# A change to a kernel

A Trainium2 kernel in raw Bass. Each change is traced through the code before it is run; then its result is given, and at the end why.

## The inputs

From the reference program:

~~~python
D_MODEL = 1024
BATCH = 1
SEQ = 256
DEPTH = 2
CTX_LEN = 256
GRID_W = 64
NORM_EPS = 1e-6
N_BRANCHES = 3
GLA_HEADS = 4
GLA_DK = D_MODEL // (2 * GLA_HEADS)
GLA_DV = D_MODEL // GLA_HEADS
GLA_QK = GLA_HEADS * GLA_DK
GLA_V = GLA_HEADS * GLA_DV
GLA_RANK = 16
GLA_TEMP = 16.0
GLA_CHUNK = 64
HEAD_DIM = 128
ATT_Q_HEADS = D_MODEL // HEAD_DIM
ATT_KV_HEADS = ATT_Q_HEADS // 4
ATT_GROUP = ATT_Q_HEADS // ATT_KV_HEADS
ATT_Q = ATT_Q_HEADS * HEAD_DIM
ATT_KV = ATT_KV_HEADS * HEAD_DIM
ROPE_THETA = 10000.0
Q_BLOCK = 128
LRU_WIDTH = D_MODEL
LRU_BLOCKS = 8
LRU_BW = LRU_WIDTH // LRU_BLOCKS
LRU_C = 8.0
LRU_CONV = 4
LRU_CONV_LEFT = 2
D_FF = 2816
FFN_CONV = 3
FFN_CONV_LEFT = 1
IN_SPLITS = (GLA_QK, GLA_QK, GLA_V, GLA_V, GLA_RANK, GLA_RANK,
             ATT_Q, ATT_KV, ATT_KV, LRU_WIDTH, LRU_WIDTH, N_BRANCHES * D_MODEL)
D_IN = 2 * GLA_QK + 2 * GLA_V + 2 * GLA_RANK + ATT_Q + 2 * ATT_KV + 2 * LRU_WIDTH + N_BRANCHES * D_MODEL
~~~

The reference program's inputs, by name, type and shape:

~~~text
x: float32 [1, 256, 1024]
c: float32 [1, 1024]
ctx: float32 [1, 256, 1024]
c_ctx: float32 [1024]
w_ada: float32 [2, 1024, 6144]
b_ada: float32 [2, 6144]
norm_gains: float32 [2, 4, 1024]
w_in: float32 [2, 1024, 9760]
gla_w_decay: float32 [2, 2, 16, 512]
gla_b_decay: float32 [2, 2, 512]
gla_norm_g: float32 [2, 1024]
att_q_norm_g: float32 [2, 128]
att_k_norm_g: float32 [2, 128]
lru_conv_w: float32 [2, 4, 1024]
lru_conv_b: float32 [2, 1024]
lru_w_gates: float32 [2, 2, 2, 8, 128, 128]
lru_b_gates: float32 [2, 2, 2, 1024]
lru_lambda: float32 [2, 2, 1024]
w_branch: float32 [2, 3, 1024, 1024]
w_out: float32 [2, 1024, 1024]
ffn_w_up: float32 [2, 1024, 5632]
ffn_conv_w: float32 [2, 3, 5632]
ffn_conv_b: float32 [2, 5632]
ffn_w_down: float32 [2, 2816, 1024]
~~~

## The kernel

This version passes the check below. Parts that the changes do not touch are left out, as marked.

~~~python
from contextlib import ExitStack
import numpy as np
import concourse.bass as bass
from concourse import mybir
F32 = mybir.dt.float32
F32R = mybir.dt.float32r
I32 = mybir.dt.int32
ALU = mybir.AluOpType
ACT = mybir.ActivationFunctionType
AX_X = mybir.AxisListType.X
P = 128
D_MODEL, SEQ, CTX, DEPTH, GRID_W = 1024, 256, 256, 2, 64
TOK = CTX + SEQ
KT = D_MODEL // P
EPS = 1e-6
HEADS, DK, DV, RANK, TEMP, CHUNK = 4, 128, 256, 16, 16.0, 64
NCH = TOK // CHUNK
AQ, AKV, HD = 8, 2, 128
BLOCKS = 8
D_FF = 2816
FT = D_FF // P
UK, UC = 4, 256
RAW = 4
ADA_RING = 2
GLA_QK_PAIRS, GLA_V_PAIRS, R_PAIRS = 4, 4, 4
ATT_Q_PAIRS = 4
DOWN_UNITS = -(-FT // UK)
DOWN_LAST = FT - UK * (DOWN_UNITS - 1)
SPLIT_UNITS = 2 * (GLA_QK_PAIRS + GLA_V_PAIRS + R_PAIRS + 8 + ATT_Q_PAIRS + 2 + 8 + 4 + 4 + 8 + 4 + FT) + 4 * DOWN_UNITS
AK, AC = 2, 512
ADA_SUM = KT // AK
ADA_UNITS = 6 * D_MODEL // AC * ADA_SUM
ADA_FIRST = 16
ADA_STAGES = [(0, "r"), (0, "br0"), (0, "aq"), (0, "lx"), (0, "y"), (0, "br2"), (0, "out"), (0, "down")]
PCOLS = {}
# ... lines 36 to 40 left out
NPAR = _at
CONSTS, READY = 20, 3
class Chain:
    def __init__(self, eng, sem):
        self.eng, self.sem, self.base, self.k, self.i, self.stride = eng, sem, 0, 0, None, 0
    def link(self, ins):
        ins.then_inc(self.sem, 1)
        self.k += 1
        at = self.base + self.k
        self.eng.wait_ge(self.sem, at if self.i is None else self.i * self.stride + at)
    def enter(self, i, stride):
        self.base, self.k, self.i, self.stride = self.base + self.k, 0, i, stride
    def leave(self, times):
        assert self.k == self.stride, (self.k, self.stride)
        self.base, self.k, self.i = self.base + times * self.stride, 0, None
def build(nc, xt, cvec, weights, w_ada, w_gate, w_lr, w_dec, params, rope, out):
    with ExitStack() as ctx:
        def sb(name, shape, dt=F32):
            return ctx.enter_context(nc.sbuf_tensor(name, shape, dt))
        def sem(name):
            return ctx.enter_context(nc.semaphore(name))
        ident = sb("ident", [P, P])
        ones = sb("ones", [P, P])
        swap = sb("swap", [P, P])
        cs = sb("cs", [P, 2, SEQ])
        scanmask = sb("scanmask", [P, NCH, CHUNK])
        keep = sb("keep", [P, 2, P])
        par = sb("par", [P, DEPTH, NPAR])
        cin = sb("cin", [P, KT, 2])
        csil = sb("csil", [P, KT, 2])
        mod = sb("mod", [P, DEPTH, 6 * KT, 2])
        gmod = sb("gmod", [P, 4, KT, 2])
        hbias = sb("hbias", [P, 32])
        sp = sb("sp", [P, 3, 16])
        wdec = sb("wdec", [2 * RANK, 2, HEADS * DK])
        wdh = sb("wdh", [2 * RANK, 2, DK])
        rstd = sb("rstd", [P, TOK])
        g_end = sb("g_end", [P, 2, NCH])
        one, eps = sb("one", [P, 1]), sb("eps", [P, 1])
        mx = sb("mx", [P, 4, 2])
        nb = sb("nb", [P, 4, 2])
        sums = sb("sums", [P, 4, 2])
        rsum = sb("rsum", [P, 4, 2])
        SLOT = 4 * TOK
        base = -(-nc.sbuf_base // 64) * 64
        slots = (nc.sbuf_usable_end - base) // SLOT
        ctx.enter_context(nc.sbuf_tensor("arena", [P, slots * TOK], F32, align_bytes=64))
        def at(name, slot, shape, dt=F32, extra=0):
            size = 4 * int(np.prod(shape[1:]))
            assert slot * SLOT + extra + size <= slots * SLOT, (name, slot, size, slots)
            return nc.alloc_sbuf_tensor_at(name, shape, dt, offset=base + slot * SLOT + extra)
        def tiles(name, slot, n, dt=F32):
            return at(name, slot, [P, n, TOK], dt)
        X, H, WR, WS, PL = 0, 8, 24, 32, 40
        M = 44
        B = M + 8
        A = B + 16
        T = A + 16
        x = tiles("x", X, KT)
        hh, hl = tiles("hh", H, KT, F32R), tiles("hl", H + KT, KT, F32R)
        wraw = [at(f"wraw{i}", WR + 2 * i, [P, UK, UC]) for i in range(RAW)]
        whi = [at(f"whi{i}", WS + 2 * i, [P, UK, UC], F32R) for i in range(2)]
        wlo = [at(f"wlo{i}", WS + 4 + 2 * i, [P, UK, UC], F32R) for i in range(2)]
        wada = [at(f"wada{i}", PL + 2 * i, [P, AK, AC]) for i in range(ADA_RING)]
        mixed = tiles("mixed", M, KT)
        bh, bl = tiles("bh", B, KT, F32R), tiles("bl", B + KT, KT, F32R)
        ada_first = [at(f"ada_first{i}", s_, [P, ADA_SUM, AK, AC]) for i, s_ in enumerate((M, A, A + 8, T))]
        ada_sum = at("ada_sum", T + 8, [P, 2, AC])
        wgate = [at(f"wgate{i}", T + 8 + i, [P, 4, P]) for i in range(2)]
        ada_sum_first = at("ada_sum_first", B + 8, [P, 2, AC])
        sq, nt = tiles("sq", B, KT), tiles("nt", B + KT, KT)
        gqk = at("gqk", A, [P, HEADS, 2, TOK])
        gv = at("gv", A + 8, [P, TOK // P, HEADS * DV])
        go = at("go", T + 0, [P, 2, TOK])
        gl_l = tiles("gl_l", B, 2)
        gl_m = tiles("gl_m", B + 2, 2)
        gl_c = tiles("gl_c", B + 4, 2)
        gl_ep = tiles("gl_ep", B + 6, 2)
        gl_ki = tiles("gl_ki", B + 8, 2)
        gl_ke = tiles("gl_ke", B + 10, 2)
        gl_qd = tiles("gl_qd", B + 12, 2)
        lr = at("lr", B + 14, [2 * RANK, TOK])
        state = at("state", M, [P, 2, NCH, DV])
        attm = tiles("attm", T + 2, 2)
        vh = at("vh", T + 4, [P, TOK // P, DV])
        keT = at("keT", T + 6, [P, 2, TOK // P, P])
        gstat = tiles("gstat", T + 8, 1)
        lrw = at("lrw", B, [P, KT, 2 * RANK])
        lrh = at("lrh", B + 2, [P, KT, P], F32R)
        lrl = at("lrl", B + 4, [P, KT, P], F32R)
        ev = [tiles(f"ev{i}", T + 4 * i, 2) for i in range(2)]
        evp = [tiles(f"evp{i}", T + 2 + 4 * i, 2) for i in range(2)]
# ... lines 133 to 149 left out
        ps = ctx.enter_context(nc.psum_tensor("ps", [P, 8, 512], F32))
        PAIR = [ps[:, 0:2], ps[:, 2:4]]
        KEEP = keep[:].bitcast(I32)
        MOD = [mod[:, l] for l in range(DEPTH)]
        s_in, s_par = sem("x_loaded"), sem("params_loaded")
        s_const, s_ready = sem("pool_consts_made"), sem("vector_consts_made")
        raw_full = [sem(f"raw_full{i}") for i in range(RAW)]
        wada_full = [sem(f"wada_full{i}") for i in range(ADA_RING)]
        s_hi, s_lo, s_used = sem("w_hi_made"), sem("w_lo_made"), sem("w_unit_used")
        gate_full = [sem(f"gate_weights{i}_full") for i in range(2)]
        ada_full = [sem(f"ada_first_full{i}") for i in range(4)]
        wada_used = sem("ada_unit_used")
        s_asum = sem("first_ada_sums_made")
        s_red, s_ada = sem("ada_columns_done"), sem("ada_columns_taken")
        taken = [sem("pair0_taken"), sem("pair1_taken")]
        s_csil, s_mod = sem("cond_silu_made"), sem("mod_made")
        s_sq, s_stat, s_rstd = sem("squares_made"), sem("stat_done"), sem("rstd_made")
        s_nt, s_hhi, s_h = sem("scaled_made"), sem("h_hi_made"), sem("h_made")
        s_x = sem("x_updated")
        s_sp, s_c4 = sem("softplus_parts_made"), sem("softplus_made")
        s_lrw, s_wdec = sem("lr_weights_loaded"), sem("decay_weights_loaded")
        s_lrz, s_lrh, s_lrl = sem("lr_pad_zeroed"), sem("lr_hi_made"), sem("lr_lo_made")
        s_lrp, s_lr = sem("lr_done"), sem("lr_copied")
        s_wdz = sem("decay_weights_zeroed")
        s_wdh, s_vh, s_gz, s_ga, s_gl = sem("head_decay_weights_copied"), sem("head_values_copied"), sem("decay_logits_done"), sem("abs_made"), sem("ln_made")
        s_gc, s_ge, s_go = sem("cum_made"), sem("decay_exps_made"), sem("decayed_qk_made")
# ... lines 176 to 190 left out
        def pcol(l, name):
            a, b = PCOLS[name]
            return par[:, l, a:b]
        def c0_of(l):
            return 0 if l < DEPTH - 1 else CTX
        def segs_of(c0):
            return [s for s in range(2) if (s + 1) * CTX > c0]
# ... lines 198 to 201 left out
        order = [(l, n) for l in range(DEPTH) for n, _, _ in stages]
# ... lines 203 to 207 left out
        assert u == DEPTH * SPLIT_UNITS and all(v % 4 == 0 for v in first_unit.values())
        def ada_before(l, name):
            return sum(ADA_SUM * pairs_of[n] // 2 for k, n in order[:order.index((l, name))] if (k, n) in ADA_STAGES)
        def takes_before(l, name):
            return 1 + sum(pairs_of[n] // 2 for k, n in order[:order.index((l, name))] if (k, n) in ADA_STAGES)
        ADA_TAKES = takes_before(1, "gqk")
        def gla_turns(eng, chain, stride, turn):
            turn(0, False, True)
            with eng.Fori(0, HEADS - 2) as i:
                if chain:
                    chain.enter(i, stride)
                turn(i + 1, True, True)
                if chain:
                    chain.leave(HEADS - 2)
            turn(HEADS - 1, True, False)
        def att_turns(eng, chain, stride, turn):
            with eng.Fori(0, AQ // 2 - 1) as i:
                if chain:
                    chain.enter(i, stride)
                turn(i, False)
                if chain:
                    chain.leave(AQ // 2 - 1)
            turn(AQ // 2 - 1, True)
        def att_item(i, k, n0, ng):
            return i * (2 * ng) + (n0 + k + 1), i + (k // (2 * ng) + AQ // AKV * (k // ng % 2)), k // ng % 2
        def ds(first, n):
            return slice(first, first + n) if isinstance(first, int) else bass.ds(first, n)
        def before(group, l, name):
            n = order.index((l, name))
            return sum(pairs_of[s] // (2 if s[:2] == "br" else 1) for _, s in order[:n] if s in group)
        PRODUCTS = ("r", "y", "br2", "up")
        CENTRES = ("lx", "up")
        def wait_taken(eng, l, name):
            n = (first_pair[l, name] + pairs_of[name]) // 2
            for j in range(2):
                eng.wait_ge(taken[j], n + 1)
        CHUNK_ORDER = [list(range(NCH)), [3, 2, 1, 0, 7, 6, 5, 4]]
        KV_BANK = (2, 6)
        HSCALE = HD ** -0.5
        def att_items(l):
            return 16 * l, len(segs_of(c0_of(l)))
        @block.sync
        def _(sp_):
            def load_ada(i, r):
                sp_.wait_ge(wada_used, i * ADA_SUM + (ADA_FIRST // 2 + r - 1))
                sp_.dma_start(wada[r % 2][:], w_ada[i * ADA_SUM + (ADA_FIRST + r)]).then_inc(wada_full[r % 2], 16)
            def load_stage(l, name):
                n, last = 2 * units_of[name], (l, name) == order[-1]
                last_ada = (l, name) == ADA_STAGES[-1]
                turns, u0, a0 = pairs_of[name] // 2, first_unit[l, name], ada_before(l, name)
                if name == "br1":
                    sp_.wait_ge(s_on, 1 + HEADS * (l + 1))
                    sp_.wait_ge(s_ada, takes_before(l, name))
                def turn(i, final):
                    for o in range(n):
                        s = o % RAW
                        if not (final and last and o >= n - RAW):
                            sp_.wait_ge(s_lo, i * n + (u0 + o + 1))
                            sp_.dma_start(wraw[s][:], weights[i * n + (u0 + RAW + o)]).then_inc(raw_full[s], 16)
                        if name == "br1" and o % 2 == 0:
                            k = o // 2
                            sp_.wait_ge(s_lz, i * 4 + (2 * BLOCKS * l + 2 * k + 2))
                            sp_.dma_start(wgate[k][:], w_gate[i * 2 + (BLOCKS * l + k)]).then_inc(gate_full[k], 16)
                        if (l, name) in ADA_STAGES:
                            for u in {1: (2,), 2: (3,), 3: () if final else (4, 5)}.get(o, ()):
                                load_ada(i, a0 + u)
# ... lines 274 to 283 left out
            for r in range(2):
                sp_.dma_start(wada[r][:], w_ada[ADA_FIRST + r]).then_inc(wada_full[r], 16)
            for l, name in order:
                load_stage(l, name)
# ... lines 288 to 291 left out
        def _(pool):
            pool.dma_start(par[:], params).then_inc(s_par, 16)
            pool.dma_start(cin[:], cvec).then_inc(s_par, 16)
            pool.dma_start(cs[:], rope).then_inc(s_par, 16)
            nc.gpsimd.memset(ident[:], 0.0).then_inc(s_const, 1)
            nc.gpsimd.memset(swap[:], 0.0).then_inc(s_const, 1)
            nc.gpsimd.memset(keep[:], 1.0).then_inc(s_const, 1)
            made = 3
            def select(v, op, fill, base, pattern, mult):
                nonlocal made
                pool.wait_ge(s_const, made)
                nc.gpsimd.affine_select(out=v, in_=v, compare_op=op, fill=fill, base=base, pattern=pattern,
                                        channel_multiplier=mult).then_inc(s_const, 1)
                made += 1
# ... lines 306 to 350 left out
        def _(act):
            chain = Chain(act, s_c_act)
            link = chain.link
            A_ = nc.scalar.activation
            def hi(b4, off):
                act.wait_ge(raw_full[off % RAW], b4 * 16 + (16 * (off // RAW) + 16))
                act.wait_ge(s_used, b4 * 4 + (off - 1))
                A_(whi[off % 2][:], wraw[off % RAW][:], ACT.Copy).then_inc(s_hi, 1)
            def pairs(l, name, evac, beside=None):
                m, last = units_of[name], (l, name) == order[-1]
                b, turns = first_unit[l, name] // 4, pairs_of[name] // 2
                def turn(i, b4, final):
                    for j in range(2):
                        for o in range(2 + m * j, m * (j + 1) + 2):
                            if not (final and o >= 2 * m):
                                hi(b4, o)
                            if beside:
                                beside(i, o - 2)
                        act.wait_ge(s_used, b4 * 4 + m * (j + 1))
                        evac(i, j)
                with act.Fori(0, turns - last) as i:
                    turn(i, i * (m // 2) + b, False)
                if last:
                    turn(turns - 1, b + (turns - 1) * (m // 2), True)
            def norm_stats(n, src, ready, c0):
                for j in range(4):
                    ready(2 * j + 2)
                    A_(sq[:, 2 * j:2 * j + 2, c0:], src[:, 2 * j:2 * j + 2, c0:], ACT.Square).then_inc(s_sq, 1)
                act.wait_ge(s_stat, n + 1)
                link(A_(rstd[:, c0:], ps[:, 6, c0:], ACT.Ln, scale=1.0 / D_MODEL, bias=eps[:]))
                A_(rstd[:, c0:], rstd[:, c0:], ACT.Exp, scale=-0.5).then_inc(s_rstd, 1)
            def make_h(l, n, shift, segs):
                for k in range(KT):
                    act.wait_ge(s_nt, KT * n + k + 1)
                    for s in segs:
                        c = slice(s * CTX, (s + 1) * CTX)
                        ins = A_(hh[:, k, c], nt[:, k, c], ACT.Identity, bias=MOD[l][:, 8 * shift + k, s:s + 1])
                    ins.then_inc(s_hhi, 1)
            for u in range(1, ADA_FIRST, 2):
                act.dma_start(ada_first[u // 4][:, u % 4], w_ada[u]).then_inc(ada_full[u // 4], 16)
            act.wait_ge(s_par, 48)
            act.wait_ge(s_ready, READY)
            A_(csil[:], cin[:], ACT.Silu).then_inc(s_csil, 1)
            act.wait_ge(s_in, 16)
            for l in range(DEPTH):
# ... lines 396 to 401 left out
                A_(sp[:, 1], pcol(l, "lam"), ACT.Relu, scale=-1.0).then_inc(s_sp, 1)
                norm_stats(4 * l, x, (lambda k: act.wait_ge(s_x, KT * (2 * l - 1) + k)) if l else (lambda k: None), 0)
                act.wait_ge(s_mod, l + 1)
                make_h(l, 2 * l, 0, (0, 1))
# ... lines 406 to 409 left out
                def copy_gqk(i, j):
                    A_(gqk[:, i * 2 + j, 0, c0:], PAIR[j][:, 0, c0:], ACT.Copy)
                    A_(gqk[:, i * 2 + j, 1, :], PAIR[j][:, 1, :], ACT.Copy).then_inc(taken[j], 1)
                def copy_gv(i, j):
                    A_(gv[:, :, bass.ds(i * 512 + 256 * j, 256)], PAIR[j].rearrange("p a (b c) -> p (a b) c", c=256),
                       ACT.Copy).then_inc(taken[j], 1)
# ... lines 416 to 435 left out
                def gla_squares(h):
                    act.wait_ge(s_o, h + (HEADS * l + 1))
                    A_(go[:, :, c0:], ps[:, 4:6, c0:], ACT.Square).then_inc(s_osq, 1)
                def gla_rstd(h):
                    act.wait_ge(s_ostat, h + (HEADS * l + 1))
                    act.wait_ge(s_on, h + (HEADS * l + 1))
                    link(A_(gstat[:, 0, c0:], ps[:, 6, c0:], ACT.Ln, scale=1.0 / DV, bias=eps[:]))
                    A_(gstat[:, 0, c0:], gstat[:, 0, c0:], ACT.Exp, scale=-0.5).then_inc(s_orstd, 1)
                def gla_turn(h, prev, nxt):
                    if prev:
                        gla_squares(h - 1)
                    act.wait_ge(s_keT, h + (HEADS * l + 1))
                    A_(keT[:].rearrange("p d t k -> p d (t k)"), ps[:, 2:4], ACT.Copy).then_inc(s_keTc, 1)
                    if prev:
                        gla_rstd(h - 1)
                    if nxt:
                        gla_prepare(h + 1)
# ... lines 453 to 456 left out
                def product(name, func):
                    n0 = before(PRODUCTS, l, name)
                    def evac(i, j):
                        act.wait_ge(s_evp, i * 2 + (n0 + j - 1)) if n0 + j - 1 > 0 else None
                        A_(ev[j][:, :, c0:], PAIR[j][:, :, c0:], func).then_inc(taken[j], 1)
                        act.wait_ge(s_evp, i * 2 + (n0 + j + 1))
                        A_(bh[:, bass.ds(i * 4 + 2 * j, 2), c0:], evp[j][:, :, c0:], ACT.Copy).then_inc(s_evh, 1)
                    return evac
                def gate(name):
                    def evac(i, j):
                        if j == 0:
                            act.wait_ge(taken[1], i + (first_pair[l, name] // 2 + 1))
                            A_(ev[0][:, :, c0:], PAIR[0][:, :, c0:], ACT.Tanh, scale=0.5).then_inc(taken[0], 1)
                        elif name == "br2":
                            act.wait_ge(s_evp, i + (before(PRODUCTS, l, name) + 1))
                            A_(mh[:, bass.ds(i * 2, 2), c0:], mixed[:, bass.ds(i * 2, 2), c0:], ACT.Copy, scale=0.5)\
                                .then_inc(s_evh, 1)
                    return evac
                pairs(l, "r", product("r", ACT.Silu))
                pairs(l, "br0", gate("br0"))
                def copy_aq(i, j):
                    A_(aqk[:, bass.ds(i * 4 + 2 * j, 2), c0:], PAIR[j][:, :, c0:], ACT.Copy).then_inc(taken[j], 1)
                def copy_akv(i, j):
                    if j == 0:
                        A_(aqk[:, AQ:], PAIR[0], ACT.Copy).then_inc(taken[0], 1)
                    else:
                        A_(av[:], PAIR[1].rearrange("p a (b c) -> p (a b) c", c=256), ACT.Copy).then_inc(taken[1], 1)
# ... lines 484 to 487 left out
                def att_squares(i, t, c):
                    for j in range(2):
                        act.wait_ge(s_asd, i * 2 + (t0 + t + j + 1))
                        A_(asq[j][:, 0, c:], aqk[:, i * 2 + (t + j), c:], ACT.Square).then_inc(s_asq, 1)
# ... lines 492 to 502 left out
                def exps(i, k):
                    g, b, (n, _, _) = segs[k % ng], k % 2, att_item(i, k, n0, ng)
                    act.wait_ge(s_nb, n)
                    for t in range(2):
                        ins = A_(prob[b][:, t, 0:(g + 1) * CTX], PAIR[b][:, t, 0:(g + 1) * CTX], ACT.Exp,
                                 scale=HSCALE, bias=nb[:, b, t:t + 1], accum_out=sums[:, b, t:t + 1])
                    ins.then_inc(s_ex, 1)
                def att_turn(i, last):
                    for k in range(2 * ng):
                        g, b, (n, head, _) = segs[k % ng], k % 2, att_item(i, k, n0, ng)
                        act.wait_ge(s_pt, n)
                        A_(probT[b][:, 0:2 * g + 2], ps[:, 4:6].rearrange("p a (b c) -> p (a b) c", c=SEQ)[:, 0:2 * g + 2],
                           ACT.Copy).then_inc(s_ptc, 1)
                        if not (last and k + 2 >= 2 * ng):
                            exps(i, k + 2)
                        act.wait_ge(s_av, n)
                        A_(bh[:, head, g * CTX:(g + 1) * CTX], ps[:, 6 + b, 0:SEQ], ACT.Copy).then_inc(s_ahi, 1)
# ... lines 520 to 522 left out
                def centre(name, dst, w, bias, c, tile):
                    def evac(i, j):
                        for f in range(2):
                            ins = A_(dst(i, j, f)[:, c:], PAIR[j][:, f, c:], ACT.Identity,
                                     scale=pcol(l, w)[:, bass.ds(tile(i, j, f), 1)],
                                     bias=pcol(l, bias)[:, bass.ds(tile(i, j, f), 1)] if w != "cw" else
                                     pcol(l, bias)[:, bass.ds(i * 4 + (2 * j + f), 1)])
                        ins.then_inc(s_eva, 1)
                    return evac
# ... lines 532 to 558 left out
                def copy_out(i, j):
                    A_(mixed[:, bass.ds(i * 4 + 2 * j, 2), c0:], PAIR[j][:, :, c0:], ACT.Copy).then_inc(taken[j], 1)
                pairs(l, "out", copy_out)
                def taken_tiles(name):
                    q0 = (first_pair[l, name]) // 2
                    return lambda k: act.wait_ge(taken[(k // 2 - 1) % 2], q0 + (k // 2 - 1) // 2 + 2)
# ... lines 565 to 568 left out
                def up(i, j):
                    for f in range(2):
                        t = i * 4 + (2 * j + f)
                        ins = A_(fa[j][:, f, c0:], PAIR[j][:, f, c0:], ACT.Identity,
                                 scale=pcol(l, "fw")[:, bass.ds(t + 2 * FT, 1)], bias=pcol(l, "fb")[:, bass.ds(t, 1)])
                    ins.then_inc(s_eva, 1)
                    act.wait_ge(taken[j], i + (first_pair[l, "up"] // 2 + 2))
                    A_(fs[j][:, 0, c0:], fa[j][:, 0, c0:], ACT.Silu).then_inc(s_fs, 1)
                    act.wait_ge(s_evp, i * 2 + (n_p + j + 1))
                    A_(fh[:, i * 2 + j, c0:], fa[j][:, 1, c0:], ACT.Copy).then_inc(s_evh, 1)
                pairs(l, "up", up)
                def copy_down(i, j):
                    A_(y2[:, bass.ds(i * 4 + 2 * j, 2), c0:] if not isinstance(i, int) else
                       y2[:, i * 4 + 2 * j:i * 4 + 2 * j + 2, c0:], PAIR[j][:, :, c0:], ACT.Copy).then_inc(taken[j], 1)
                pairs(l, "down", copy_down)
                norm_stats(4 * l + 3, y2, taken_tiles("down"), c0)
        @block.vector
        def _(dve):
            chain = Chain(dve, s_c_dve)
            link = chain.link
            V = nc.vector
            def lo(b4, off):
                dve.wait_ge(s_hi, b4 * 4 + (off + 1))
                V.tensor_tensor(wlo[off % 2][:], wraw[off % RAW][:], whi[off % 2][:].bitcast(F32), ALU.subtract)\
                    .then_inc(s_lo, 1)
            def pairs(l, name, evac, stride=0, beside=None):
                m, last = units_of[name], (l, name) == order[-1]
                b, turns = first_unit[l, name] // 4, pairs_of[name] // 2
                stride += ADA_SUM if (l, name) in ADA_STAGES else 0
                def turn(i, b4, final):
                    for j in range(2):
                        for o in range(2 + m * j, m * (j + 1) + 2):
                            if (l, name) in ADA_STAGES:
                                for u in {2: (0,), 3: (1,), 4: (2, 3)}.get(o, ()):
                                    ada_unit(l, name, i, u)
                            if not (final and o >= 2 * m):
                                lo(b4, o)
                            if beside:
                                beside(i, o - 2)
                        if j and (l, name) in ADA_STAGES:
                            take_mod(l, name, i)
                        if evac:
                            evac(i, j)
                with dve.Fori(0, turns - last) as i:
                    chain.enter(i, stride)
                    turn(i, i * (m // 2) + b, False)
                    chain.leave(turns - last)
                if last:
                    turn(turns - 1, b + (turns - 1) * (m // 2), True)
            def ada_products(dst, w, u):
                for kt in range(AK):
                    for c in range(2):
                        v, k = dst[:, c], csil[:, AK * u + kt, c:c + 1]
                        ins = (V.tensor_scalar(v, w[:, kt], k, None, ALU.mult) if u == kt == 0 else
                               V.scalar_tensor_tensor(v, w[:, kt], k, v, ALU.mult, ALU.add))
                    if kt < AK - 1:
                        link(ins)
                return ins
            def ada_unit(l, name, i, u):
                a0 = ada_before(l, name)
                dve.wait_ge(wada_full[u % 2], i * (8 * ADA_SUM) + (8 * a0 + 16 * (u // 2) + 16))
                ada_products(ada_sum, wada[u % 2], u).then_inc(wada_used, 1)
                dve.wait_ge(wada_used, i * ADA_SUM + (ADA_FIRST // 2 + a0 + u + 1))
            def take_mod(l, name, i):
                a0 = (ADA_FIRST + ada_before(l, name)) // ADA_SUM
                layer, first = a0 // (ADA_UNITS // ADA_SUM), a0 % (ADA_UNITS // ADA_SUM)
                dve.wait_ge(s_red, i + (takes_before(l, name) + 2))
                add_bias(layer, i * 4 + 4 * first, 4, 4).then_inc(s_ada, 1)
            def add_bias(layer, t, n, bank):
                return V.tensor_tensor(mod[:, layer, ds(t, n), :], ps[:, bank, 0:2 * n].rearrange("p (t s) -> p t s", s=2),
                                       pcol(layer, "b_ada")[:, ds(t, n), None].broadcast_to([P, n, 2]), ALU.add)
            def gains(l, norms):
                for n in norms:
                    m, plus = ((1, 1.0), (2, 0.0), (4, 1.0), (5, 0.0))[n]
                    link(V.scalar_tensor_tensor(gmod[:, n], MOD[l][:, 8 * m:8 * m + 8], plus,
                                                pcol(l, "gains")[:, 8 * n:8 * n + 8, None].broadcast_to([P, KT, 2]),
                                                ALU.add, ALU.mult))
            def split_h(l, n, gain, shift, segs):
                c0 = segs[0] * CTX
                dve.wait_ge(s_rstd, n_stat[n] + 1)
                for k0 in range(0, KT, 2):
# ... lines 650 to 655 left out
                    for k in (k0, k0 + 1):
                        dve.wait_ge(s_hhi, KT * n + k + 1)
                        for s in segs:
                            c = slice(s * CTX, (s + 1) * CTX)
                            ins = V.scalar_tensor_tensor(hl[:, k, c], nt[:, k, c], MOD[l][:, 8 * shift + k, s:s + 1],
                                                         hh[:, k, c].bitcast(F32), ALU.add, ALU.subtract)
                        ins.then_inc(s_h, 1)
            def residual(n, src, gain, segs):
                dve.wait_ge(s_rstd, n + 1)
                for k in range(KT):
                    for s in segs:
                        c = slice(s * CTX, (s + 1) * CTX)
                        link(V.scalar_tensor_tensor(src[:, k, c], src[:, k, c], gmod[:, gain, k, s:s + 1], rstd[:, c],
                                                    ALU.mult, ALU.mult))
                    c = slice(segs[0] * CTX, TOK)
                    V.tensor_tensor(x[:, k, c], x[:, k, c], src[:, k, c], ALU.add).then_inc(s_x, 1)
            n_stat = {0: 0, 1: 2, 2: 4, 3: 6}
            V.memset(ones[:], 1.0).then_inc(s_ready, 1)
            V.memset(one[:], 1.0).then_inc(s_ready, 1)
            V.memset(eps[:], EPS).then_inc(s_ready, 1)
            link(V.memset(scanmask[:], 1.0))
            link(V.memset(scanmask[:, :, 0:1], 0.0))
            for s, k in ((taken[0], 1), (taken[1], 1), (s_ltz, 2), (s_on, 1), (s_lz, 4), (wada_used, ADA_FIRST // 2), (s_asd, 2), (s_lh, 1), (s_alo, 4)):
                dve.sem_inc(s, k)
            dve.wait_ge(s_par, 48)
            dve.wait_ge(s_const, CONSTS)
            dve.wait_ge(s_in, 16)
            for l in range(DEPTH):
                c0, segs = c0_of(l), segs_of(c0_of(l))
                W = TOK - c0
                if l == 0:
                    dve.wait_ge(s_csil, 1)
                    for g, dst in ((2, ada_sum), (3, ada_sum_first)):
                        dve.wait_ge(ada_full[g], 64)
                        for u in range(ADA_SUM):
                            link(ada_products(dst, ada_first[g][:, u], u))
                        dve.sem_inc(s_asum, 1)
                    dve.wait_ge(s_red, 2)
                    add_bias(0, 0, 8, 4)
                    add_bias(0, 8, 8, 5).then_inc(s_ada, 1)
                dve.wait_ge(s_ada, 1 if l == 0 else ADA_TAKES)
                gains(l, range(4) if l else (0,))
                link(V.tensor_scalar(hbias[:], pcol(l, "b_gate"), 0.5, None, ALU.mult))
                dve.wait_ge(s_sp, l + 1)
                link(V.tensor_tensor(sp[:, 0], sp[:, 0], sp[:, 1], ALU.add))
                V.tensor_scalar(sp[:, 2], sp[:, 0], -4.0, None, ALU.mult).then_inc(s_c4, 1)
                V.memset(attm[:], 0.0).then_inc(s_mod, 1)
# ... lines 703 to 715 left out
                def chunks(v):
                    return v.rearrange("p (n c) -> p n c", c=CHUNK)
# ... lines 718 to 756 left out
                def gla_norm(h):
                    dve.wait_ge(s_orstd, h + (HEADS * l + 1))
                    for t in range(2):
                        ins = V.scalar_tensor_tensor(gqk[:, h, t, c0:], ps[:, 4 + t, c0:],
                                                     pcol(l, "g_gla")[:, ds(h * 2 + t, 1)], gstat[:, 0, c0:],
                                                     ALU.mult, ALU.mult)
                    ins.then_inc(s_on, 1)
# ... lines 764 to 790 left out
                def product(name, other):
                    n0, q0 = before(PRODUCTS, l, name), first_pair[l, name]
                    def evac(i, j):
                        dve.wait_ge(taken[j], i + (q0 // 2 + 2))
                        V.tensor_tensor(evp[j][:, :, c0:], ev[j][:, :, c0:], other(i, j), ALU.mult).then_inc(s_evp, 1)
                        dve.wait_ge(s_evh, i * 2 + (n0 + j + 1))
                        t = bass.ds(i * 4 + 2 * j, 2)
                        V.tensor_tensor(bl[:, t, c0:], evp[j][:, :, c0:], bh[:, t, c0:].bitcast(F32), ALU.subtract)\
                            .then_inc(s_b, 1)
                    return evac
# ... lines 801 to 827 left out
                if l == 0:
                    dve.wait_ge(s_ada, takes_before(l, "akv"))
                    gains(l, (1, 2, 3))
                pairs(l, "akv", None)
                t0 = (AQ + AKV) * l
                def att_norm(i, t, c):
                    for j in range(2):
                        v = aqk[:, i * 2 + (t + j), c:]
                        V.scalar_tensor_tensor(v, v, pcol(l, "g_qk")[:, bass.ds(i * 2 + (t + j), 1)],
                                               astat[:, i * 2 + (t + j), c:], ALU.mult, ALU.mult).then_inc(s_anorm, 1)
                    for j in range(2):
                        v = aqk[:, i * 2 + (t + j), CTX:]
                        dve.wait_ge(s_anorm, i * 2 + (t0 + t + j + 1))
                        V.tensor_tensor(arot[j][:, 1], v, cs[:, 0], ALU.mult)
                        dve.wait_ge(s_arot, i * 2 + (t0 + t + j + 1))
                        link(V.tensor_tensor(arot[j][:, 0], ps[:, 4 + j, 0:SEQ], cs[:, 1], ALU.mult))
                        V.tensor_tensor(v, arot[j][:, 0], arot[j][:, 1], ALU.add).then_inc(s_arope, 1)
                for half in range(2):
                    dve.wait_ge(s_arstd, 3 * l + half + 1)
# ... lines 847 to 853 left out
                def row_max(i, k):
                    g, b, (n, _, _) = segs[k % ng], k % 2, att_item(i, k, n0, ng)
                    dve.wait_ge(s_sc, n)
                    link(V.tensor_reduce(mx[:, b], PAIR[b][:, :, 0:(g + 1) * CTX], AX_X, ALU.max))
                    V.tensor_scalar(nb[:, b], mx[:, b], -HSCALE, None, ALU.mult).then_inc(s_nb, 1)
                def normalise(i, k):
                    g, b, (n, _, _) = segs[k % ng], k % 2, att_item(i, k, n0, ng)
                    dve.wait_ge(s_ex, n)
                    link(V.reciprocal(rsum[:, b], sums[:, b]))
                    for t in range(2):
                        v = prob[b][:, t, 0:(g + 1) * CTX]
                        ins = V.tensor_scalar(v, v, rsum[:, b, t:t + 1], None, ALU.mult)
                    ins.then_inc(s_pn, 1)
                def att_turn(i, last):
                    for k in range(2 * ng):
                        g, b, (n, head, _) = segs[k % ng], k % 2, att_item(i, k, n0, ng)
                        if not (last and k + 2 >= 2 * ng):
                            row_max(i, k + 2)
                        if not (last and k + 1 >= 2 * ng):
                            normalise(i, k + 1)
                        dve.wait_ge(s_ahi, n)
                        c = slice(g * CTX, (g + 1) * CTX)
                        V.tensor_tensor(bl[:, head, c], ps[:, 6 + b, 0:SEQ], bh[:, head, c].bitcast(F32), ALU.subtract)\
                            .then_inc(s_alo, 1)
# ... lines 878 to 881 left out
                def seg(v, c):
                    return v.rearrange("p (s t) -> p s t", t=CTX)[:, c // CTX:]
                def taps(name, dst, taps_, c, tile, n0, q0):
                    def evac(i, j):
                        dve.wait_ge(s_eva, i * 2 + (n0 + j + 1))
                        for n, (k, sh) in enumerate(taps_):
                            for f in range(2):
                                o, v = seg(dst(i, j, f), c), seg(PAIR[j][:, f], c)
                                a, b = (slice(-sh, None), slice(0, sh)) if sh < 0 else (slice(0, CTX - sh), slice(sh, CTX))
                                a, b = (slice(-sh, CTX), slice(0, CTX + sh)) if sh < 0 else (a, b)
                                ins = V.scalar_tensor_tensor(o[:, :, a], v[:, :, b], tile(i, j, f, k), o[:, :, a],
                                                             ALU.mult, ALU.add)
                            if n < len(taps_) - 1:
                                link(ins)
                        ins.then_inc(taken[j], 1)
# ... lines 897 to 901 left out
                def lru(i, o):
# ... lines 903 to 905 left out
                    if o % 2 == 0:
                        dve.wait_ge(s_la2, n)
                        V.scalar_tensor_tensor(l_a2[:], l_a2[:], 1.0, l_th[:], ALU.add, ALU.mult).then_inc(s_lv, 1)
                        link(V.scalar_tensor_tensor(l_ti[:], l_ti[:], 1.0, xc[:, i * 2 + j, None]
                                                    .broadcast_to([P, 2, TOK]), ALU.add, ALU.mult))
# ... lines 911 to 916 left out
                    link(V.tensor_tensor_scan(l_h[:, 1, CTX:][:, ::-1], l_a[:, 1, CTX:][:, ::-1],
                                              l_ti[:, 1, CTX:][:, ::-1], l_h[:, 1, 0:1], ALU.mult, ALU.add))
                    V.tensor_tensor(v[:, c0:], l_h[:, 0, c0:], l_h[:, 1, c0:], ALU.add).then_inc(s_lh, 1)
                pairs(l, "br1", gate("br1"), stride=9, beside=lru)
                dve.wait_ge(s_lh, 1 + BLOCKS * (l + 1))
# ... lines 922 to 927 left out
                up_taps = taps("up", lambda i, j, f: fa[j][:, f], ((0, -1), (2, 1)), c0,
                               lambda i, j, f, k: pcol(l, "fw")[:, bass.ds(i * 4 + (2 * FT * k + 2 * j + f), 1)],
                               before(CENTRES, l, "up"), first_pair[l, "up"])
                def up(i, j):
                    up_taps(i, j)
                    dve.wait_ge(s_fs, i * 2 + (FT * l + j + 1))
                    V.tensor_tensor(fa[j][:, 1, c0:], fs[j][:, 0, c0:], fa[j][:, 1, c0:], ALU.mult).then_inc(s_evp, 1)
                    dve.wait_ge(s_evh, i * 2 + (n_p + j + 1))
                    V.tensor_tensor(fl[:, i * 2 + j, c0:], fa[j][:, 1, c0:], fh[:, i * 2 + j, c0:].bitcast(F32),
                                    ALU.subtract).then_inc(s_b, 1)
                pairs(l, "up", up, stride=2)
                dve.wait_ge(s_b, before(PRODUCTS, l, "up") + FT)
                pairs(l, "down", None)
                residual(4 * l + 3, y2, 3, segs)
        @block.tensor
        def _(pe):
            mm = nc.tensor.matmul
            def ada_reduce(src, bank, at_):
                for f in range(AC // P):
                    for c in range(2):
                        ins = mm(ps[:, bank, at_ + 2 * f + c:at_ + 2 * f + c + 1], src[:, c, f * P:(f + 1) * P],
                                 ones[:, 0:1], start=True, stop=True)
                ins.then_inc(s_red, 1)
            def ada_turn(l, name, i):
                pe.wait_ge(wada_used, i * ADA_SUM + (ADA_FIRST // 2 + ada_before(l, name) + ADA_SUM))
                pe.wait_ge(s_ada, i + takes_before(l, name))
                ada_reduce(ada_sum, 4, 0)
            def lru_gates(l, i, k):
                if k == 0:
                    wait_taken(pe, l, "lx")
                pe.wait_ge(gate_full[k], i * 16 + (8 * BLOCKS * l + 16))
                for d in range(2):
                    pe.wait_ge(s_ltz, i * 4 + (2 * BLOCKS * l + 2 * k + d + 1))
                    for g in range(2):
                        ins = mm(ps[:, 4 + 2 * d + g], wgate[k][:, 2 * d + g, :], xc[:, i * 2 + k, :],
                                 start=True, stop=True)
                    ins.then_inc(s_lz, 1)
            def project(l, name, moving, feature_major=True, ready=None, ready_pair=0):
                m, turns = units_of[name], pairs_of[name] // 2
                b, q2 = first_unit[l, name] // 4, first_pair[l, name] // 2
                with pe.Fori(0, turns) as i:
                    b4 = i * (m // 2) + b
                    for j in range(2):
                        pe.wait_ge(taken[j], i + (q2 + 1))
                        mh_, ml_, c = moving(i, j)
                        for h in range(m):
# ... lines 974 to 980 left out
                            for part, (w, parts) in enumerate(((w_h, (mh_, ml_)), (w_l, (mh_,)))):
                                if part:
                                    pe.wait_ge(s_lo, b4 * 4 + (o + 1))
                                for r in range(4 if token_major else 2):
                                    for x_ in parts:
                                        for k in range(nk):
                                            kk = UK * h + k
                                            first = h == 0 and k == 0 and part == 0 and x_ is mh_
                                            final = h == m - 1 and k == nk - 1 and part == 1
                                            if token_major:
                                                ins = mm(PAIR[j][:, r // 2, 256 * (r % 2):256 * (r % 2 + 1)],
                                                         x_[:, kk, r * P:(r + 1) * P], w[:, k, :],
                                                         start=first and r % 2 == 0, stop=final and r % 2 == 1,
                                                         skip_group_check=True)
                                            else:
                                                c_ = c[r]
                                                ins = mm(PAIR[j][:, r, c_:], w[:, k, r * P:(r + 1) * P], x_[:, kk, c_:],
                                                         start=first, stop=final)
                            ins.then_inc(s_used, 1)
                            if name == "br1" and o % 2 == 0:
                                lru_gates(l, i, o // 2)
                            if (l, name) in ADA_STAGES and o == 3:
                                ada_turn(l, name, i)
            def sum_squares(n, c0):
                for j in range(4):
                    pe.wait_ge(s_sq, 4 * n + j + 1)
                    for k in (2 * j, 2 * j + 1):
                        ins = mm(ps[:, 6, c0:], ones[:], sq[:, k, c0:], start=k == 0, stop=k == KT - 1)
                ins.then_inc(s_stat, 1)
            def normed(n):
                return lambda h: pe.wait_ge(s_h, KT * n + UK * (h + 1))
            def split(l, name, each):
                n, most = before(PRODUCTS, l, name), pairs_of[name] // (2 if name[:2] == "br" else 1)
                return lambda h: pe.wait_ge(s_b, n + min(UK * (h + 1) // each, most))
            pe.wait_ge(s_ready, READY)
            pe.wait_ge(s_const, CONSTS)
            pe.wait_ge(s_csil, 1)
            for l in range(DEPTH):
                c0, segs = c0_of(l), segs_of(c0_of(l))
                if l == 0:
                    for g in range(2):
                        pe.wait_ge(ada_full[g], 64)
                        for f in range(AC // P):
                            t = 4 * g + f
                            for k in range(KT):
                                mm(ps[:, 4, 2 * t:2 * t + 2], ada_first[g][:, k // AK, k % AK, f * P:(f + 1) * P],
                                   csil[:, k, :], start=k == 0, stop=k == KT - 1)
                    for g, src in ((2, ada_sum), (3, ada_sum_first)):
                        pe.wait_ge(s_asum, g - 1)
                        ada_reduce(src, 5, 8 * (g - 2))
                sum_squares(4 * l, 0)
                both = (0, 0)
                project(l, "gqk", lambda i, j: (hh, hl, (c0, 0)), ready=normed(2 * l))
                project(l, "gv", lambda i, j: (hh, hl, None), feature_major=False)
                pe.wait_ge(s_lrh, l + 1)
                for x_ in (hh, hl):
                    for k in range(KT):
                        mm(ps[:, 7, :], lrh[:, k, :], x_[:, k, :], start=k == 0 and x_ is hh, stop=False)
                pe.wait_ge(s_lrl, l + 1)
                for k in range(KT):
                    ins = mm(ps[:, 7, :], lrl[:, k, :], hh[:, k, :], start=False, stop=k == KT - 1)
                ins.then_inc(s_lrp, 1)
                pe.wait_ge(s_lr, l + 1)
                t_first = c0 // P
                def gla_decays(h):
                    pe.wait_ge(s_wdh, h + (HEADS * l + 1))
                    for d in range(2):
                        ins = mm(ps[:, d], wdh[:, d, :], lr[:], start=True, stop=True)
                    ins.then_inc(s_gz, 1)
                def gla_stat(h):
                    pe.wait_ge(s_osq, h + (HEADS * l + 1))
                    for v in range(2):
                        ins = mm(ps[:, 6, c0:], ones[:], go[:, v, c0:], start=v == 0, stop=v == 1)
                    ins.then_inc(s_ostat, 1)
# ... lines 1055 to 1121 left out
                wait_taken(pe, l, "akv")
                pe.wait_ge(s_ada, takes_before(l, "akv"))
                def att_sums(i, t, c):
                    for j in range(2):
                        n = i * 2 + (t0 + t + j + 1)
                        pe.wait_ge(s_asq, n)
                        mm(ps[:, i * 2 + j, c:], ones[:], asq[j][:, 0, c:], start=True, stop=True).then_inc(s_asd, 1)
                def att_swap(i, t):
                    for j in range(2):
                        n = i * 2 + (t0 + t + j + 1)
                        pe.wait_ge(s_anorm, n)
                        pe.wait_ge(s_arope, n - 2) if t0 + t + j > 1 else None
                        mm(ps[:, 4 + j, 0:SEQ], swap[:], aqk[:, i * 2 + (t + j), CTX:], start=True, stop=True)\
                            .then_inc(s_arot, 1)
# ... lines 1136 to 1144 left out
                def scores(i, k):
                    g, b, (n, _, kv) = segs[k % ng], k % 2, att_item(i, k, n0, ng)
                    if k % ng == 0:
                        pe.wait_ge(s_qc, i * 2 + (AQ * l + k // ng + 1))
                    for t in range(2):
                        q0 = g * CTX + t * P
                        ins = mm(PAIR[b][:, t, 0:(g + 1) * CTX], qcur[kv][:, 0, q0:q0 + P],
                                 aqk[:, AQ + kv, 0:(g + 1) * CTX], start=True, stop=True)
                    ins.then_inc(s_sc, 1)
# ... lines 1154 to 1187 left out
def units(w, order):
    k_tiles = -(-w.shape[0] // (P * UK)) * UK
    if w.shape[0] < P * k_tiles:
        w = np.concatenate([w, np.zeros((P * k_tiles - w.shape[0], w.shape[1]), w.dtype)])
    got = []
    for cols in order:
        v = w[:, cols].reshape(k_tiles // UK, UK, P, UC).transpose(0, 2, 1, 3)
        got.append(v)
    return np.concatenate(got)
# ... lines 1197 to 1205 left out
        def branch(n):
            a = units(w_in, pair(gate0 + D_MODEL * n)[:4])
            b = units(g["w_branch"][l, n], pair(0)[:4])
            return np.stack([a.reshape(4, 2, P, UK, UC), b.reshape(4, 2, P, UK, UC)], 1).reshape(16, P, UK, UC)
# ... lines 1210 to 1249 left out
def kernel(**inputs):
# ... lines 1251 to 1254 left out
    for name, a in lay_out(inputs).items():
        a = np.ascontiguousarray(a)
        arrays[f"in_{name}"] = a
        args.append(nc.dram_tensor(f"in_{name}", a.shape, mybir.dt.from_np(a.dtype), kind="ExternalInput").ap())
    args.append(nc.dram_tensor("out_x", (P, KT, SEQ), F32, kind="ExternalOutput").ap())
# ... lines 1260 to 1264 left out
~~~

## The check

Each version is built for the chip and then run in the instruction-level simulator with its race detector on. The run must end, and the outputs must be finite and agree with the reference within bounds. A version can fail by a data race, a semaphore race, a deadlock, NaN or inf, wrong values, a read of memory that it has not written, or a refusal by the build. The simulator fills memory that was never written with NaN and refuses most reads of bytes that still belong to an earlier tile. The race detector takes semaphore waits and drains, with what follows from them, as order. Queue order serves between TensorE's matmuls and transposes, except in the row-tile case below; on another engine it does not order a compute instruction's write after an earlier compute instruction's read, whatever the distance. It also counts as data races, when nothing orders them, two engines on one PSUM bank and 32-partition quadrant, reads included; two matmuls from different row tiles of one tiling mode into one bank and quadrant; and two Pool instructions in which different Q7 cores both read or both write the same 16 partitions, the cores being counted from each operand's start partition. A wait on an engine's compute instruction covers its earlier compute instructions. Most reads of SBUF or PSUM bytes last written under another tensor's name are refused, padding included.

## Change 1, to the kernel above

~~~diff
--- before.py
+++ after.py
@@ -68,6 +68,8 @@
         par = sb("par", [P, DEPTH, NPAR])
         cin = sb("cin", [P, KT, 2])
         csil = sb("csil", [P, KT, 2])
+        csil32 = sb("csil32", [P, KT, 32])
+        pick = sb("pick", [P, 2])
         mod = sb("mod", [P, DEPTH, 6 * KT, 2])
         gmod = sb("gmod", [P, 4, KT, 2])
         hbias = sb("hbias", [P, 32])
@@ -106,7 +108,8 @@
         bh, bl = tiles("bh", B, KT, F32R), tiles("bl", B + KT, KT, F32R)
         ada_first = [at(f"ada_first{i}", s_, [P, ADA_SUM, AK, AC]) for i, s_ in enumerate((M, A, A + 8, T))]
         ada_sum = at("ada_sum", T + 8, [P, 2, AC])
-        wgate = [at(f"wgate{i}", T + 8 + i, [P, 4, P]) for i in range(2)]
+        ada_rows = at("ada_rows", T + 9, [P, AC])
+        wgate = [at(f"wgate{i}", PL + 2 * i, [P, 4, P]) for i in range(2)]
         ada_sum_first = at("ada_sum_first", B + 8, [P, 2, AC])
         sq, nt = tiles("sq", B, KT), tiles("nt", B + KT, KT)
         gqk = at("gqk", A, [P, HEADS, 2, TOK])
@@ -160,6 +163,8 @@
         ada_full = [sem(f"ada_first_full{i}") for i in range(4)]
         wada_used = sem("ada_unit_used")
         s_asum = sem("first_ada_sums_made")
+        s_c32 = sem("padded_cond_made")
+        s_rowc = sem("ada_rows_copied")
         s_red, s_ada = sem("ada_columns_done"), sem("ada_columns_taken")
         taken = [sem("pair0_taken"), sem("pair1_taken")]
         s_csil, s_mod = sem("cond_silu_made"), sem("mod_made")
@@ -594,13 +599,11 @@
             def pairs(l, name, evac, stride=0, beside=None):
                 m, last = units_of[name], (l, name) == order[-1]
                 b, turns = first_unit[l, name] // 4, pairs_of[name] // 2
-                stride += ADA_SUM if (l, name) in ADA_STAGES else 0
                 def turn(i, b4, final):
                     for j in range(2):
                         for o in range(2 + m * j, m * (j + 1) + 2):
-                            if (l, name) in ADA_STAGES:
-                                for u in {2: (0,), 3: (1,), 4: (2, 3)}.get(o, ()):
-                                    ada_unit(l, name, i, u)
+                            if (l, name) in ADA_STAGES and o == 5:
+                                copy_rows(l, name, i)
                             if not (final and o >= 2 * m):
                                 lo(b4, o)
                             if beside:
@@ -624,11 +627,9 @@
                     if kt < AK - 1:
                         link(ins)
                 return ins
-            def ada_unit(l, name, i, u):
-                a0 = ada_before(l, name)
-                dve.wait_ge(wada_full[u % 2], i * (8 * ADA_SUM) + (8 * a0 + 16 * (u // 2) + 16))
-                ada_products(ada_sum, wada[u % 2], u).then_inc(wada_used, 1)
-                dve.wait_ge(wada_used, i * ADA_SUM + (ADA_FIRST // 2 + a0 + u + 1))
+            def copy_rows(l, name, i):
+                dve.wait_ge(wada_used, i * ADA_SUM + (ADA_FIRST // 2 + ada_before(l, name) + ADA_SUM))
+                V.tensor_copy(ada_rows[:], ps[:, 5, :]).then_inc(s_rowc, 1)
             def take_mod(l, name, i):
                 a0 = (ADA_FIRST + ada_before(l, name)) // ADA_SUM
                 layer, first = a0 // (ADA_UNITS // ADA_SUM), a0 % (ADA_UNITS // ADA_SUM)
@@ -679,12 +680,16 @@
                 dve.sem_inc(s, k)
             dve.wait_ge(s_par, 48)
             dve.wait_ge(s_const, CONSTS)
+            V.memset(csil32[:], 0.0).then_inc(s_ready, 1)
+            V.tensor_reduce(pick[:], ident[:].rearrange("p (j c) -> p c j", c=32)[:, 0:2], AX_X, ALU.add).then_inc(s_ready, 1)
+            dve.wait_ge(s_ready, READY + 2)
             dve.wait_ge(s_in, 16)
             for l in range(DEPTH):
                 c0, segs = c0_of(l), segs_of(c0_of(l))
                 W = TOK - c0
                 if l == 0:
                     dve.wait_ge(s_csil, 1)
+                    V.tensor_copy(csil32[:, :, 0:2], csil[:]).then_inc(s_c32, 1)
                     for g, dst in ((2, ada_sum), (3, ada_sum_first)):
                         dve.wait_ge(ada_full[g], 64)
                         for u in range(ADA_SUM):
@@ -948,10 +953,22 @@
                         ins = mm(ps[:, bank, at_ + 2 * f + c:at_ + 2 * f + c + 1], src[:, c, f * P:(f + 1) * P],
                                  ones[:, 0:1], start=True, stop=True)
                 ins.then_inc(s_red, 1)
+            def ada_round(l, name, i, r):
+                a0 = ada_before(l, name)
+                if r == 0:
+                    pe.wait_ge(s_rowc, i + (takes_before(l, name) - 1))
+                for j in range(2):
+                    pe.wait_ge(wada_full[j], i * (8 * ADA_SUM) + (8 * a0 + 16 * r + 16))
+                for j in range(4):
+                    ins = mm(ps[32 * j:32 * j + 32, 5, :], csil32[:, 4 * r + j, :], wada[j // 2][:, j % 2, :],
+                             start=r == 0, stop=r == 1, tile_position=(0, 32 * j))
+                ins.then_inc(wada_used, 2)
             def ada_turn(l, name, i):
-                pe.wait_ge(wada_used, i * ADA_SUM + (ADA_FIRST // 2 + ada_before(l, name) + ADA_SUM))
+                pe.wait_ge(s_rowc, i + takes_before(l, name))
                 pe.wait_ge(s_ada, i + takes_before(l, name))
-                ada_reduce(ada_sum, 4, 0)
+                for f in range(AC // P):
+                    ins = mm(ps[:, 4, 2 * f:2 * f + 2], ada_rows[:, f * P:(f + 1) * P], pick[:], start=True, stop=True)
+                ins.then_inc(s_red, 1)
             def lru_gates(l, i, k):
                 if k == 0:
                     wait_taken(pe, l, "lx")
@@ -999,6 +1016,8 @@
                             ins.then_inc(s_used, 1)
                             if name == "br1" and o % 2 == 0:
                                 lru_gates(l, i, o // 2)
+                            if (l, name) in ADA_STAGES and o in (0, 2):
+                                ada_round(l, name, i, o // 2)
                             if (l, name) in ADA_STAGES and o == 3:
                                 ada_turn(l, name, i)
             def sum_squares(n, c0):
@@ -1018,6 +1037,7 @@
             for l in range(DEPTH):
                 c0, segs = c0_of(l), segs_of(c0_of(l))
                 if l == 0:
+                    pe.wait_ge(s_c32, 1)
                     for g in range(2):
                         pe.wait_ge(ada_full[g], 64)
                         for f in range(AC // P):
~~~

### Trace

1. Hunks in order.
 - `csil32 [P,8,32]` and `pick [P,2]` are added in SBUF, 1024 and 8 bytes per partition.
 - `ada_rows` is placed at slot T+9. `wgate` moves from T+8+i to `PL + 2 * i`.
 - Semaphores `s_c32` and `s_rowc` are added.
 - DVE `pairs` drops the ADA stride and `ada_unit`, and calls `copy_rows` at o == 5.
 - `copy_rows` reads bank 5 and writes `ada_rows`.
 - DVE setup writes `csil32` and `pick` on `s_ready`, then copies `csil` with `s_c32`.
 - PE gains `ada_round`, which writes bank 5 in four column tiles; `ada_turn` now reads `ada_rows` and `pick` into bank 4.
 - `project` calls `ada_round` after units 0 and 2. PE waits `s_c32` at the start.

2. New constants. `V.memset(csil32...)` and the `tensor_reduce` into `pick` each add 1 to `s_ready`, and DVE then waits READY+2 = 5. The copy of `csil` into columns 0:2 therefore follows the memset, and `s_c32` on that copy also covers `pick` for PE. The view of `ident` as (j c) gives pick[p,c] = 1 exactly when p % 32 == c. `ident` is ordered by `s_const` at CONSTS. Every operand is written before PE reads it.

3. The arithmetic of `ada_round`. In round r, j = 0..3 uses k-tile 4r+j, which is unit 2r + j//2 and inner tile j%2, matching `wada[j // 2][:, j % 2, :]`. The output is partitions 32j:32j+32 at column tile 32j with N = 512, one bank. `start` in round 0 clears only its own quadrant, as the Trainium skill's PSUM page states for zero regions. Four column tiles in one bank are not different row tiles. Rows 32j and 32j+1 hold partial sums; the `pick` product adds the four groups into two columns per 128 features. The values would be correct on correct weights.

4. Counts in stage (0,"r"), where a0 = 0 and takes_before = 1. `wada_used` starts at 8. Round 0 waits both `wada_full` at 16 and raises `wada_used` to 10. Sync's units 2 and 3 wait for 9 and 10, so both proceed. Round 1 waits 32 and raises it to 12. `copy_rows` waits for 12 and `s_rowc` becomes 1, which `ada_turn` wants. Trip 1 waits 48 and 64. For the last stage, "down", m = 6 and DVE still meets o == 5 once per trip.

5. Could `copy_rows` and `ada_turn` lock each other? DVE reaches o == 5 after lo(4), which needs hi(4), which needs `s_used` at trip base + 3. PE has finished unit 2 by then, and round 1 comes directly after unit 2. `ada_turn` comes after unit 3 and its `s_used` increment. Nothing PE owes DVE before the copy lies behind the `s_rowc` wait, so there is no cycle.

6. The stride hunk. `ada_unit` used `link` ADA_SUM times per trip, one for each unit (AK-1 = 1). Both the links and the added stride are gone, so `chain.leave` still finds k equal to stride.

7. `ada_rows` overlaps the upper half of `ada_sum` (T+8 and T+9). After setup nothing writes or reads `ada_sum`; its PE readers precede the PE work that leads to `wada_used` 12, so the first `ada_rows` write is ordered. The next copy follows PE's `ada_turn` reads because round 0 of the next trip is later on PE and `wada_used` carries the order.

8. Bank 5 before round 0 of "r". Its first wait is `pe.wait_ge(s_rowc, 0)`, which is empty. The previous reader of bank 5 is DVE's `gla_norm(3)` through `ps[:, 4 + t, c0:]`, signalled by `s_on`. Formerly PE wrote bank 4 only after DVE's `ada_unit`, later on the DVE queue than `gla_norm`; that wait left with the hunk. The lines of PE between `gla_stat` and `project(l, "r")` are partly left out, so a wait on `s_on` there cannot be excluded. This place stays a suspicion.

9. Bank 5 before round 0 of "y" has a similar shape. `lru_gates(3, k=1)` writes banks 4 to 7 during br1, and their consumers run in `beside` after hi(4) and lo(4). By the printed lines of `project`, PE's unit 0 of "y" needs only lo(4) and `taken[0]`, which came from evac j = 0, before that `beside`. The `s_rowc` wait is satisfied by the last copy in "lx". The reading lines of `lru` are left out, so this is also a probable, not proven, bank race.

10. The new place of `wgate`. `wada[0]` covers slots PL and PL+1, `wada[1]` PL+2 and PL+3. `wgate[0]` is 4*128*4 = 2048 bytes at PL, and `wgate[1]` is the same size at PL+2. Each lies on the first half of a `wada` buffer. Question: is `wada` empty during br1?

11. The stage turns are r 2, br0 4, aq 2, lx 2, y 2, br2 4, out 2, down 2: 20 turns, 80 units, and 80 + 16 = 96 units for two layers. So ada_before(0,"lx") = 32 and ada_before(0,"y") = 40. Stage br1 runs between lx (whose result `lru_gates` awaits) and y, and is not in ADA_STAGES.

12. In the last trip of lx, i = 1, sync at o == 3 evaluates `() if final else (4, 5)`. The calls that pass `final` are in omitted lines. The defined `last_ada` names (0,"down"), and every later stage's first two units have no other printed loader: within a trip only u = 2, 3 are loaded for the same trip. The cumulative `wada_full` target for y, 8*40 + 16 = 336, needs 21 loads per buffer, units 0 to 41, so units 40 and 41 must be prefetched in lx. They are `load_ada(1, 36)` and `load_ada(1, 37)`: buffers 0 and 1, waiting `wada_used` 47 and 48, both reached after lx's last round (8 + 40 = 48).

13. Next on sync, br1 waits `s_on` and `s_ada` at takes_before = 11. The latter says that lx's take is done, and says nothing about the two prefetch DMAs. At o = 0 and 2 it issues `sp_.dma_start(wgate[k][:], ...)` after an `s_lz` wait. No wait on `wada_full` stands there; the only waiter for those two loads is PE's `ada_round` in y. The Trainium skill's DMA page says that two DMAs on the same queue or engine are not ordered, and only the full completion count orders them. The loads of unit 40 into `wada[0]` and of gates into `wgate[0]` write the same 2048 bytes per partition with no order.

14. Even when the loads happen to land in turn, y's round 0 reads `wada[0][:, 0, :]`, bytes last written as `wgate[0]`. That is a read of another tensor's data, but it comes a stage later than the conflicting write.

15. Weighing. The pair of DMA writes on PL is unordered on every schedule, and step 8's bank 5 conflict, if real, comes earlier and is the same kind. The refused read of `wada` in y comes later. The build has no visible objection to column-tile operands. The expected first failure is a data race, with the stale-name read as the alternative.

Verdict before the run: it fails with a data race (chance of passing: 4 in 100).

### Result

The version failed with a data race.

~~~text
RaceCondition: Single-core race (core 0)
WRITE(wgate0_71) without proper synchronization with prior op WRITE(wada0_60) that updates wada_full0 to 336, but this WRITE only waited on wada_full0 >= 320. Both are SDMA packets (numbered per (queue, engine) ring, over the whole run, in the order their producers registered them): prior is packets on HWDGE queue of SP (qSPDynamicHW) engines 0,1,2,3,4,5,6,7,8,9,10,11,12,13,14,15 (#113 on engine 0); current is packets on HWDGE queue of SP (qSPDynamicHW) engines 0,1,2,3,4,5,6,7,8,9,10,11,12,13,14,15 (#116 on engine 0): same ring (engine 0), but no packet from #113 up to (not including) #116 car [cut]
Prior Instruction I-542 :  SP DMACopy out=[dt.float32@wada0_60_set:[[1024, 128], [1, 1024]], R64[SP_bcreg0_lo:SP_bcreg0_hi]] in=[dt.float32@in_w_ada_set:R[SP_tmp_540][[1024, 128], [1, 1024]], R64[SP_bcreg0_lo:SP_bcreg0_hi]] queue=qSPDynamicHW mode=Copy oob_is_err=True cce_op=AluOpType.bypass single_packet=False ant_dge_precooked=True  update:S[wada_full0]+=16
Current Instruction I-581 :  SP DMACopy out=[dt.float32@wgate0_71_set:[[512, 128], [1, 512]], R64[SP_bcreg0_lo:SP_bcreg0_hi]] in=[dt.float32@in_w_gate_set:R[SP_tmp_579][[512, 128], [1, 512]], R64[SP_bcreg0_lo:SP_bcreg0_hi]] queue=qSPDynamicHW mode=Copy oob_is_err=True cce_op=AluOpType.bypass single_packet=False ant_dge_precooked=True  update:S[gate_weights0_full]+=16
~~~

## Trying a fix

Step 13 found it: I-542 is unit 40's prefetch, raising wada_full0 from 320 to 336, and I-581 is wgate0 at PL. The message's ending is cut. Repair `wgate`'s address: T+8 and T+9 are free throughout br1. Step 9's likely bank 5 race also needs an `s_ltz` wait.

~~~diff
--- before.py
+++ after.py
@@ -110,5 +110,5 @@
         ada_sum = at("ada_sum", T + 8, [P, 2, AC])
         ada_rows = at("ada_rows", T + 9, [P, AC])
-        wgate = [at(f"wgate{i}", PL + 2 * i, [P, 4, P]) for i in range(2)]
+        wgate = [at(f"wgate{i}", T + 8 + i, [P, 4, P]) for i in range(2)]
         ada_sum_first = at("ada_sum_first", B + 8, [P, 2, AC])
         sq, nt = tiles("sq", B, KT), tiles("nt", B + KT, KT)
@@ -958,4 +958,6 @@
                 if r == 0:
                     pe.wait_ge(s_rowc, i + (takes_before(l, name) - 1))
+                    if name == "y":
+                        pe.wait_ge(s_ltz, 2 * BLOCKS * (l + 1) + 2)
                 for j in range(2):
                     pe.wait_ge(wada_full[j], i * (8 * ADA_SUM) + (8 * a0 + 16 * r + 16))
~~~

The gate loads leave the ring buffers. `wgate[1]` shares T+9 with `ada_rows`, but sync's `s_ada` wait covers its last read, and `wada_used` orders the gate matmuls before the next copy. `s_ltz` should end at 2 + 16 in layer 0, so 18 clears bank 5 before y. Its increments after the first 2 are in left-out lines; a count set too high would deadlock. Stages after br1 have not yet run and may hide another fault. Chance of passing: 80 in 100.

The patched version passed the check.

The run confirms that moving `wgate` back removes the reported race (not run on a chip). That line cures the fault and takes back only the move of `wgate`; the rest of the change stays. The added `s_ltz` wait rests on left-out increments: the pass shows that 18 is reachable, not that the wait is needed. Whether it is needed rests on left-out lines. By the waits in `lru_gates`, 17 seems to stand for the last use of banks 4 and 5 and 18 for that of banks 6 and 7 as well, so 18 is probably one count more than bank 5 asks for.

## Why change 1 failed

The rule is on the Trainium skill's DMA page: a shared queue or engine does not order one DMA's write after an earlier DMA's write, and a wait for the earlier one's full completion count does. Within one ring a later write does come after an earlier read, but here both are writes. Before the change, `wgate` lay on `ada_sum`'s slots, which no prefetch targets, and in layer 0 br1's `s_ada` wait covered their last use. A chip would be harmed (not run): if the prefetch lands last, the first gates are overwritten, and if the gates land last, the adaptive weights lose 2048 bytes per partition. Br1 has four trips, each with a gate load into either buffer, so a wait for the prefetch alone would end this race but would not save the prefetched weights for "y".

The trace in hindsight. The forecast was right. Steps 10 to 13 decided it. Step 12 rested on the left-out calls that pass `final`; the reported update to 336 confirms that the prefetch happens. Steps 8 and 9 leaned on left-out lines. Step 8's place is unchanged in the patched version and no race was reported there, so for the checker it is closed, by lines not printed. The "probable" bank 5 race of step 9 was reported by neither run: the first ended before "y", and the patched version adds a wait at that place, so its pass does not show that the race existed. The stale-name read of step 14 was not reached in the failing run; the patched version does not have it, since `wgate` no longer overlaps `wada`.

To carry over. When a buffer is moved onto a ring that is idle in one stage, check whether the previous stage prefetches into that ring for a later one, and whether the new writer waits for those loads and leaves their data alone.
